# A change to a kernel

A Trainium2 kernel in raw Bass. Each change is traced through the code before it is run; then its result is given, and at the end why.

## The inputs

From the reference program:

~~~python
D_MODEL = 1024
BATCH = 1
SEQ = 1024
DEPTH = 1
DEC_BATCH = 8
DEC_SEQ = 4
PAST_LEN = 256
PAGE_SIZE = 128
A_HEADS = 4
A_DK = 128
A_DV = 128
A_WIDTH_K = A_HEADS * A_DK
A_WIDTH_V = A_HEADS * A_DV
HGRN_CHUNK = 64
SB_HEADS = 8
SB_HEAD_DIM = 64
SB_WIDTH = SB_HEADS * SB_HEAD_DIM
SB_BLOCK = 128
SB_BIAS_HI = -2.0
SB_BIAS_LO = -8.0
C_CH = 512
CONV_W = 31
D_FF = 4 * D_MODEL
N_BRANCH = 3
EPS = 1e-6
IN_SIZES = (A_WIDTH_K, A_WIDTH_K, A_WIDTH_V, A_WIDTH_V, SB_WIDTH, SB_WIDTH, SB_WIDTH, 2 * C_CH, N_BRANCH * D_MODEL)
IN_WIDTH = sum(IN_SIZES)
kernel_name = 'hgrn2_stickbreak_conformer_gated_hybrid_step'
_drawn_inputs = setup_inputs
def setup_inputs(seed: int = 0) -> dict:
    key = jax.random.key(seed)
    ks = jax.random.split(key, 32)
    f32 = jnp.float32
    n_pages = PAST_LEN // PAGE_SIZE
    n_used = DEC_BATCH * n_pages
    n_phys = (5 * n_used + 3) // 4
    nrm = lambda k, shape, s: (jax.random.normal(k, shape, f32) * s)
    gain = lambda k, shape: 1.0 + 0.05 * jax.random.normal(k, shape, f32)
    perm = jax.random.permutation(ks[5], n_phys)[:n_used]
    sb_bias = jnp.linspace(SB_BIAS_HI, SB_BIAS_LO, SB_HEADS, dtype=f32)[None, :] + nrm(ks[24], (DEPTH, SB_HEADS), 0.1)
    return {
        'x_prompt': nrm(ks[0], (BATCH, SEQ, D_MODEL), 1.0),
        'x_sample': nrm(ks[1], (DEC_BATCH, DEC_SEQ, D_MODEL), 1.0),
        'cache_k': nrm(ks[2], (DEPTH, n_phys, PAGE_SIZE, SB_HEADS, SB_HEAD_DIM), 1.0),
        'cache_v': nrm(ks[3], (DEPTH, n_phys, PAGE_SIZE, SB_HEADS, SB_HEAD_DIM), 1.0),
        'page_table': perm.reshape(DEC_BATCH, n_pages).astype(jnp.int32),
        'state_hgrn': nrm(ks[4], (DEPTH, DEC_BATCH, A_HEADS, A_DK, A_DV), 0.5),
        'state_conv': nrm(ks[6], (DEPTH, DEC_BATCH, CONV_W - 1, C_CH), 0.5),
        'g_pre_mix': gain(ks[7], (DEPTH, D_MODEL)),
        'g_post_mix': gain(ks[8], (DEPTH, D_MODEL)),
        'g_pre_ffn': gain(ks[9], (DEPTH, D_MODEL)),
        'g_post_ffn': gain(ks[10], (DEPTH, D_MODEL)),
        'w_in': nrm(ks[11], (DEPTH, D_MODEL, IN_WIDTH), D_MODEL ** -0.5),
        'hgrn_lb': nrm(ks[12], (DEPTH, A_WIDTH_K), 1.0),
        'a_norm': gain(ks[13], (DEPTH, A_DV)),
        'w_pa': nrm(ks[14], (DEPTH, A_WIDTH_V, D_MODEL), A_WIDTH_V ** -0.5),
        'w_pb': nrm(ks[15], (DEPTH, SB_WIDTH, D_MODEL), SB_WIDTH ** -0.5),
        'sb_bias': sb_bias,
        'conv_w': nrm(ks[16], (DEPTH, CONV_W, C_CH), CONV_W ** -0.5),
        'conv_b': nrm(ks[17], (DEPTH, C_CH), 0.02),
        'ln_g': gain(ks[18], (DEPTH, C_CH)),
        'ln_b': nrm(ks[19], (DEPTH, C_CH), 0.02),
        'w_pc': nrm(ks[20], (DEPTH, C_CH, D_MODEL), C_CH ** -0.5),
        'w_o': nrm(ks[21], (DEPTH, D_MODEL, D_MODEL), D_MODEL ** -0.5),
        'w_ff1': nrm(ks[22], (DEPTH, D_MODEL, D_FF), D_MODEL ** -0.5),
        'w_ff2': nrm(ks[23], (DEPTH, D_FF, D_MODEL), D_FF ** -0.5),
    }
def setup_inputs(seed=0):
    import zlib
    import numpy as np
    out = dict(_drawn_inputs(seed))
    spreads = {}
    factors = {'conv_b': 2.833, 'ln_b': 5.557}
    for name, (base, spread) in spreads.items():
        noise = np.random.default_rng([zlib.crc32(name.encode()), seed]).standard_normal(out[name].shape)
        drawn = base * np.exp(spread * noise) if base else spread * noise
        out[name] = __import__('jax').numpy.asarray(drawn.astype(out[name].dtype))
    for name, factor in factors.items():
        out[name] = (out[name] * factor).astype(out[name].dtype)
    return out
~~~

## The kernel

This version passes the check below. Parts that the changes do not touch are left out, as marked.

~~~python
from contextlib import ExitStack
import concourse.bass as bass
from concourse import mybir
F32 = mybir.dt.float32
F32R = mybir.dt.float32r
U8 = mybir.dt.uint8
I32 = mybir.dt.int32
ALU = mybir.AluOpType
ACT = mybir.ActivationFunctionType
P = 128
D = 1024
KD = D // P
TP, NSEQ, TS = 1024, 8, 4
T = TP + NSEQ * TS
G = 3
GW = T // G
NH = 4
DH = 64
PAST = 256
NPG = 2
CH = TP // P
SM = NSEQ * TS
CW = 31
PAD = CW - 1
FF = 4096
FCH = 8
EPS = 1e-6
SBK = PAST + SM
NEG_BIG = -1e30
ZMAX = 40.0
C_QA, C_FA, C_IA, C_GA, C_QB, C_KB, C_VB, C_UA, C_UG, C_GL = (
    0, 512, 1024, 1536, 2048, 2560, 3072, 3584, 4096, 4608)
PRE = 5
A_UNITS, B_UNITS = 8, 6
PER = A_UNITS + B_UNITS
GPG = 5
NGATE = 3 * KD
U2 = PRE + PER * NH - 1
LEVELS = (128, 64, 32, 16, 8, 4, 2)
NL = len(LEVELS)
PK = {}
# ... lines 42 to 47 left out
NPK = _at
A_Z, A_L, A_AT = (0, 1024, 2048), (3072, 4096), 5120
A_KS, A_VS, A_QPAD, A_QFULL, A_VT, A_ZS, A_LS, A_ATS = 6144, 8192, 10240, 10816, 10880, 12032, 12320, 12608
A_OB, A_U, A_US, A_ACC = 12832, 13888, 14944, 15216
B_T1, B_B, B_D, B_W, B_KK, B_ATT, B_QB, B_KD = 0, 1056, 2112, (3168, 4224), 5280, 6336, 7392, 8448
B_VA, B_KDT, B_S0, B_O, B_OSQ, B_RS = 9504, 10656, 11808, 12832, 13888, 14944
ARENA = A_ACC + T
class Signal:
    def __init__(self, sem, per, before=0):
        self.sem, self.per, self.before = sem, per, before
    def wait(self, eng, p, k):
        eng.wait_ge(*self.at(p, k))
    def at(self, p, k):
        return self.sem, p * self.per + (self.before + k)
class Chain:
    def __init__(self, eng, sem, start=0):
        self.eng, self.sem, self.n, self.start = eng, sem, 0, start
    def mark(self, ins):
        ins.then_inc(self.sem, 1)
        self.n += 1
    def wait(self):
        self.eng.wait_ge(self.sem, self.start + self.n)
    def link(self, ins):
        self.mark(ins)
        self.wait()
def build(nc, dr):
    ctx = ExitStack()
    with ctx:
        def sem(name):
            return ctx.enter_context(nc.semaphore(name))
        def sb(name, shape, dt, stack=ctx):
            return stack.enter_context(nc.sbuf_tensor(name, shape, dt))
        s_h = ExitStack()
        hh = sb("h_hi", [P, KD, T], F32R, s_h)
        hl = sb("h_lo", [P, KD, T], F32R, s_h)
# ... lines 83 to 86 left out
        ln_sum = sb("ln_sum", [P, T], F32)[:, :]
        ln_stat = sb("ln_stat", [P, T], F32)[:, :]
# ... lines 89 to 92 left out
        ones = sb("ones", [P, P], F32)
        pk = sb("params", [P, NPK], F32)
        eps = sb("eps", [P, 1], F32)
# ... lines 96 to 123 left out
        x4 = sb("x_again", [P, KD, T], F32, s4)
        acc4_gap = sb("gap4", [P, NH, T], F32, s4)
        mix = sb("mix", [P, KD, T], F32, s4)
# ... lines 127 to 138 left out
        ps = ctx.enter_context(nc.psum_tensor("psum", [P, 8, 512], F32))
        flat = ps[:, :, :].rearrange("p b n -> p (b n)")
        def bank(b, n=512, rows=slice(0, P)):
            return ps[rows, b, 0:n]
        def banks(b, n):
            return flat[:, 512 * b:512 * b + n]
        def A(off, n, rows=slice(0, P)):
            return ar[rows, off:off + n]
        def par(name, j=0, n=1):
            a = PK[name][0] + j
            return pk[:, a:a + n]
        ident = par("ident", 0, P)
        neg = par("neg", 0, P)
        xT = A(0, KD * T).rearrange("p (k t) -> p k t", k=KD)
# ... lines 153 to 155 left out
        S = lambda name, per=0, before=0: Signal(sem(name), per, before)
        const_in = sem("const_in")
        pages_in = sem("pages_in")
        x_in = [sem(f"x_in{f}") for f in range(KD)]
        ones_set = sem("ones_set")
# ... lines 161 to 217 left out
        ln_seq_v, ln_seq_a, ln_pe = sem("ln_vector"), sem("ln_scalar"), sem("ln_sums")
        o_hi_set, o_ready = sem("o_hi_set"), sem("o_split")
        y_free, gate_in = sem("y_read"), [sem(f"gate_in{j}") for j in range(2)]
        gate_ready, m_seq = sem("gate_ready"), sem("mixed_chain")
# ... lines 222 to 224 left out
        n4_sum, n4_rs = sem("norm_sum"), sem("norm_rstd")
        x1_seq = sem("x1_chain")
        x1_stored = sem("x1_stored")
        x1_ready = sem("x1_ready")
        h2_full, h2_hi = sem("h2_full"), sem("h2_hi")
        h2_ready = sem("h2_split")
        hid_relu, hid_sq, hid_hi, hid_ready = sem("hid_relu"), sem("hid_squared"), sem("hid_hi_set"), sem("hid_split")
        acc_added = sem("ff_added")
        y_seq, y_ready, y_stored = sem("y_chain"), [sem("y_ready_even"), sem("y_ready_odd")], sem("y_stored")
# ... lines 234 to 236 left out
        def wait_apart(eng, *waits):
            waits = [(s, v if isinstance(v, int) else nc.snap(v)) for s, v in waits]
            eng.wait_ge(ones_set, 1)
            for s, v in waits:
                eng.wait_ge(s, v)
# ... lines 242 to 246 left out
        A_COLS = (C_FA, None, C_QA, None, C_IA, None, C_GA, None)
        B_COLS = (C_KB, C_VB, C_QB, C_UA, C_UG, None)
        def gate_of(jj, more):
            if jj < A_UNITS:
                return jj // 2 if A_COLS[jj] is None else None
            if not more:
                return 4 + jj - A_UNITS
            return 4 if B_COLS[jj - A_UNITS] is None else None
        def cols_of(jj, p, more):
            g = gate_of(jj, more)
            if g is not None:
                return p * (GPG * P) + (g * P + C_GL)
            return p * P + (A_COLS[jj] if jj < A_UNITS else B_COLS[jj - A_UNITS] + P)
        def units(more):
            return PER if more else PER - 1
        def slot2(u):
            return u % 2, u // 2
        def load_unit2(sp, u, p, cols):
            s, n = slot2(u)
            if u >= 2:
                wait_apart(sp, (w_split, p * PER + (u - 1)))
            sp.dma_start(raw[:, s, :, :], w_in[:, :, bass.ds(cols, P)]).then_inc(w_landed[s], 16)
        def split_unit2(pool, u, p):
            s, n = slot2(u)
            over = [(unit_done, p * PER + (u - 1))] if u >= 2 else []
            wait_apart(pool, (w_landed[s], p * (8 * PER) + 16 * (n + 1)), *over)
            pool.tensor_copy(wh[:, s, :, :], raw[:, s, :, :]).then_inc(w_hi_set, 1)
            pool.wait_ge(w_hi_set, p * PER + (u + 1))
            pool.tensor_tensor(wl[:, s, :, :], raw[:, s, :, :], wh[:, s, :, :].bitcast(F32),
                               ALU.subtract).then_inc(w_split, 1)
        def load_unit3(sp, v, slot, src, kt):
            wait_apart(sp, (w_split, v + (U2 - 1)))
            sp.dma_start(raw[:, slot, 0:kt, :], src).then_inc(w_landed[slot], 16)
        def split_unit3(pool, v, slot, use, kt):
            wait_apart(pool, (w_landed[slot], (use + (U2 // 2 + 1)) * 16), (unit_done, v + (U2 - 1)))
            pool.tensor_copy(wh[:, slot, 0:kt, :], raw[:, slot, 0:kt, :]).then_inc(w_hi_set, 1)
            pool.wait_ge(w_hi_set, v + (U2 + 1))
            pool.tensor_tensor(wl[:, slot, 0:kt, :], raw[:, slot, 0:kt, :], wh[:, slot, 0:kt, :].bitcast(F32),
                               ALU.subtract).then_inc(w_split, 1)
        def product(pe, slot, ks, kt, xh, xl, b0):
            for k in ks:
                for w, x in ((wh, xh), (wh, xl), (wl, xh)):
                    for g in range(G):
                        mm = pe.matmul(ps[:, b0 + g, 0:GW], w[:, slot, k, :], x[:, k, g * GW:(g + 1) * GW],
                                       start=(k == 0 and w is wh and x is xh), stop=(k == kt - 1 and w is wl))
            return mm
        @block.sync
        def _(sp):
            sp.dma_start(pk[:, :], dr["params"]).then_inc(const_in, 16)
            sp.dma_start(mask_f, dr["masks"]).then_inc(const_in, 16)
            sp.dma_start(pages[:, :], dr["pages"]).then_inc(pages_in, 16)
            for f in range(KD):
                sp.dma_start(xT[:, f, :], dr["xT"][f * P:(f + 1) * P, :]).then_inc(x_in[f], 16)
            for u in range(PRE):
                load_unit2(sp, u, 0, B_COLS[u])
            for jj in range(3):
# ... lines 303 to 309 left out
            def branch_weights(x, i, j):
                load_unit3(sp, i * 2 + (8 * x + j), j, w_p[BRANCH[x]][:, :, bass.ds(i * (2 * P) + j * P, P)], NH)
            def branch_gate(x, i, j):
                wait_apart(sp, (y_free, i * 2 + (8 * x + j + 1)))
                sp.dma_start(gs[:, j, :], dr["g_d"][bass.ds(i * (2 * P) + (BRANCH[x] * D + j * P), P), :])\
                    .then_inc(gate_in[j], 16)
# ... lines 316 to 326 left out
                def store_gate(jj):
                    g = gate_of(jj, more)
                    wait_apart(sp, staged.at(p, jj + 1))
                    sp.dma_start(dr["g_d"][bass.ds(p * (GPG * P) + g * P, P), :], gl[:, g % 2, :])\
                        .then_inc(gl_stored[g % 2].sem, 16)
# ... lines 332 to 402 left out
            for x, src, dst in ((2, "c_d", cf), (1, "oa_d", of)):
                sp.dma_start(dst[:, :, :], dr[src].rearrange("(k p) t -> p k t", p=P)).then_inc(of_in[x], 16)
            for x in range(3):
                with sp.Fori(0 if x else 1, 4) as i:
# ... lines 407 to 413 left out
            sp.wait_ge(unit_done, U2 + 24)
            sp.dma_start(x4[:, :, :], dr["xT"].rearrange("(k p) t -> p k t", p=P)).then_inc(x4_in, 16)
            with sp.Fori(0, FCH) as c:
                for j in range(4):
# ... lines 418 to 426 left out
        def _(pool):
            for u in range(PRE):
                split_unit2(pool, u, 0)
            with pool.Fori(0, NH - 1) as p:
                for jj in range(PER):
                    split_unit2(pool, PRE + jj, p)
            for jj in range(PER - 1):
                split_unit2(pool, PRE + jj, NH - 1)
            with pool.Fori(0, 12) as n:
                split_unit3(pool, n * 2, 0, n, NH)
                split_unit3(pool, n * 2 + 1, 1, n, NH)
            with pool.Fori(12, 16) as n:
                split_unit3(pool, n * 2, 0, n, KD)
                split_unit3(pool, n * 2 + 1, 1, n, KD)
            with pool.Fori(0, FCH) as c:
                for j in range(12):
                    split_unit3(pool, c * 12 + (32 + j), j % 2, c * 6 + (16 + j // 2), KD if j < 4 else NH)
            pool.wait_ge(x5_in, 16)
            for f in range(1, KD, 2):
                pool.wait_ge(y_seq, f + 1)
                pool.tensor_tensor(acc[:, f, :], acc[:, f, :], hl[:, f, :].bitcast(F32), ALU.add)\
                    .then_inc(y_ready[1], 1)
        @block.tensor
        def _(pe):
            def unit_part(u, p, ks):
                if 0 in ks:
                    pe.wait_ge(w_split, p * PER + (u + 1))
                    if u:
                        pe.wait_ge(staged.sem, p * PER + u)
                mm = product(pe, u % 2, ks, KD, hh, hl, 0)
                if KD - 1 in ks:
                    mm.then_inc(unit_done, 1)
            def square_sum(sq, b0, f):
                for g in range(G):
                    mm = pe.matmul(ps[:, b0 + g, 0:GW], ones[:, :], sq[:, g * GW:(g + 1) * GW],
                                   start=(f == 0), stop=(f == KD - 1))
                return mm
# ... lines 464 to 491 left out
            def turn_a(p, i):
                a_ready.wait(pe, p, i + 1)
                if i:
                    at_ready.wait(pe, p, i)
                if i == 8:
                    os_read.wait(pe, p, 1)
                for kb in range(i // 2 + 1):
                    mm = pe.transpose(banks(5, 1024)[:, kb * P:(kb + 1) * P], zb[i % 3][:, kb * P:(kb + 1) * P], ident)
                mm.then_inc(t_done.sem, 1)
            def values(p, i):
                qb, e = divmod(i, 2)
                at_ready.wait(pe, p, i + 1)
                if e == 0 and qb:
                    o_read.wait(pe, p, qb)
                for kb in range(qb + 1):
                    mm = pe.matmul(ps[DH * e:DH * e + DH, 7, (qb % 4) * P:(qb % 4 + 1) * P],
                                   vtok[:, kb, DH * e:DH * e + DH], atv[:, kb * P:(kb + 1) * P],
                                   start=(kb == 0), stop=(kb == qb))
                mm.then_inc(av_done.sem, 1)
            def sample_scores(p):
                ks_in.wait(pe, p, 32 * NSEQ * NPG)
                q_pad.wait(pe, p, 1)
                for b in range(NSEQ):
                    pe.matmul(ps[0:64, 4, 0:PAST], A(A_QPAD + 64 * b, 64), ksv[:, b, :],
                              start=(b == 0), stop=(b == NSEQ - 1))
                pe.matmul(ps[0:64, 4, PAST:SBK], A(A_QFULL, 64), kT[:, TP:T], start=True, stop=True)\
                    .then_inc(zs_ready.sem, 1)
            def sample_turn(p):
                wait_apart(pe, as_ready.at(p, 1))
                for j in range(2):
                    pe.transpose(ps[:, 6, 64 * j:64 * j + 64], A(A_ZS + P * j, P, slice(0, 64)), ident[0:64, 0:64])
                pe.transpose(ps[0:SM, 6, 128:192], A(A_ZS + PAST, SM, slice(0, 64)), ident[0:64, 0:64])\
                    .then_inc(ts_done.sem, 1)
            def sample_values(p):
                ats_ready.wait(pe, p, 1)
                pe.matmul(ps[:, 6, 256:320], vtok[0:SM, 8, :], ats[0:SM, 2, :], start=True, stop=False,
                          skip_group_check=True)
                for b in range(NSEQ):
                    for g in range(NPG):
                        mm = pe.matmul(ps[:, 6, 256 + 8 * b:264 + 8 * b], vsv[:, b, g, :], ats[:, g, 8 * b:8 * b + 8],
                                       start=False, stop=(b == NSEQ - 1 and g == NPG - 1), skip_group_check=True)
                mm.then_inc(os_done.sem, 1)
# ... lines 534 to 538 left out
            def turn9(src, b0):
                for c in range(CH):
                    pe.transpose(banks(b0, 1024)[:, c * P:(c + 1) * P], src[:, c * P:(c + 1) * P], ident)
                return pe.transpose(ps[0:SM, 7, 0:P], src[:, TP:T], ident)
            def level_product(p, idx, left, right, b0, sample):
                for c in range(CH):
                    mm = pe.matmul(banks(b0, 1024)[:, c * P:(c + 1) * P], left[:, c * P:(c + 1) * P],
                                   right[:, c * P:(c + 1) * P], start=True, stop=True)
                if sample:
                    mm = pe.matmul(ps[0:SM, 7, 0:SM], left[:, TP:T], right[:, TP:T], start=True, stop=True)
                mm.then_inc(lev_done.sem, 1)
            def group(p, more):
                def half(jj, h):
                    if jj < units(more):
                        unit_part(PRE + jj, p, range(4 * h, 4 * h + 4))
                def half_b(s):
                    half(A_UNITS + s // 2, s % 2)
# ... lines 556 to 630 left out
                group(p, True)
            group(NH - 1, False)
            def ln_sums(r):
                for g in range(G):
                    pe.wait_ge(ln_seq_v, LN_V[r])
                    if LN_A[r * G + g]:
                        pe.wait_ge(ln_seq_a, LN_A[r * G + g])
                    pe.matmul(ps[:, 6 + (r * G + g) % 2, 0:GW], ones[:, :], ln_sum[:, g * GW:(g + 1) * GW],
                              start=True, stop=True).then_inc(ln_pe, 1)
            def branch_units(x, i):
                for j in range(2):
                    pe.wait_ge(w_split, i * 2 + (U2 + 8 * x + j + 1))
                    pe.wait_ge(y_free, i * 2 + (8 * x + j + 1))
                    for k in range(NH):
                        if j == 0:
                            pe.wait_ge(o_ready, 4 * x + k + 1)
                        mm = product(pe, j, (k,), NH, oh, ol, 3 * j)
                    mm.then_inc(unit_done, 1)
            pe.wait_ge(staged.sem, U2)
            branch_units(0, 0)
            ln_sums(0)
            with pe.Fori(1, 4) as i:
                branch_units(0, i)
            ln_sums(1)
            for x in (1, 2):
                with pe.Fori(0, 4) as i:
                    branch_units(x, i)
            def wo_unit(i, j, first):
                pe.wait_ge(w_split, i * 2 + (U2 + 24 + j + 1))
                if not first:
                    pe.wait_ge(mix_read, i * 2 + (j - 1))
                if first and j == 0:
                    pe.wait_ge(y_free, 25)
                    for k in range(KD):
                        pe.wait_ge(m_ready, k + 1)
                        mm = product(pe, j, (k,), KD, hh, hl, 0)
                else:
                    if first:
                        pe.wait_ge(y_free, 26)
                    mm = product(pe, j, range(KD), KD, hh, hl, 3 * j)
                mm.then_inc(unit_done, 1)
            wo_unit(0, 0, True)
            wo_unit(0, 1, True)
            with pe.Fori(1, 4) as i:
                wo_unit(i, 0, False)
                wo_unit(i, 1, False)
            def norm_sum(src, value, sem_in, sem_out):
                pe.wait_ge(sem_in, value)
                for g in range(G):
                    mm = pe.matmul(ps[:, g, 0:GW], ones[:, :], src[:, g * GW:(g + 1) * GW], start=True, stop=True)
                mm.then_inc(sem_out, 1)
# ... lines 682 to 688 left out
            with pe.Fori(0, FCH) as c:
                for j in range(4):
# ... lines 691 to 694 left out
                        pe.wait_ge(hid_relu, c * 4 + (j - 1))
                    for k in range(KD):
                        if j == 0:
                            pe.wait_ge(h2_ready, k + 1)
                        mm = product(pe, j % 2, (k,), KD, hh, hl, 3 * (j % 2))
                    mm.then_inc(unit_done, 1)
                for j in range(8):
# ... lines 702 to 710 left out
                    mm.then_inc(unit_done, 1)
            pe.wait_ge(acc_added, 8 * FCH + 2)
            norm_sum(ss5, KD, fin_ss, n4_sum)
        @block.scalar
        def _(act):
            IDN = ACT.Identity
            lnexp = lambda: act.preload_act_table_set("natural_log_exp_and_others")
            lnexp()
            for f in range(KD):
                act.wait_ge(x_in[f], 16)
                if f >= 2:
                    act.wait_ge(x_summed, f - 1)
                act.activation(sq1[:, f % 2, :], xT[:, f, :], ACT.Square).then_inc(x_squared, 1)
            act.wait_ge(x_summed, KD)
            act.wait_ge(ones_set, 2)
            psg = lambda b0: ps[:, b0:b0 + G, 0:GW]
            v3 = lambda ap: ap.rearrange("p (g t) -> p g t", g=G)
            act.activation(v3(rs1), psg(3), ACT.Ln, bias=eps[:, 0:1], scale=1.0 / D).then_inc(a_seq, 1)
            act.wait_ge(a_seq, 1)
            act.activation(rs1, rs1, ACT.Exp, scale=-0.5).then_inc(h_rstd, 1)
            for f in range(KD):
                act.wait_ge(h_full, f + 1)
                act.activation(hh[:, f, :], xT[:, f, :], ACT.Copy).then_inc(h_hi_set, 1)
            def stage(u, p, dst, scale=None):
                act.wait_ge(unit_done, p * PER + (u + 1))
                ins = (act.activation(v3(dst), psg(0), ACT.Copy) if scale is None else
                       act.activation(v3(dst), psg(0), ACT.Copy, scale=scale))
                ins.then_inc(staged.sem, 1)
            B_DST = ((kT[:, :], None), (vT[:, :], None), (qT[:, :], DH ** -0.5), (ua[:, :], None), (ug[:, :], None))
            A_DST = (fT[:, :], qA[:, :], iT[:, :], gA[:, :])
            def gate_conv():
                act.activation(ug[:, :], ug[:, :], ACT.Sigmoid).then_inc(ug_sig.sem, 1)
                lnexp()
# ... lines 744 to 747 left out
            def stage_unit(jj, p, more):
                g = gate_of(jj, more)
                if jj >= units(more):
                    return
                if g is not None:
                    if g >= 2:
                        gl_stored[g % 2].wait(act, p, 16 * (g // 2))
                    stage(PRE + jj, p, gl[:, g % 2, :])
                elif jj < A_UNITS:
                    stage(PRE + jj, p, A_DST[jj // 2])
                else:
                    stage(PRE + jj, p, *B_DST[jj - A_UNITS])
# ... lines 760 to 763 left out
            CHAIN_A = 3
            def group(p, more):
                ch = Chain(act, a_seq, p * CHAIN_A + 1)
                v_turned.wait(act, p, 1)
                act.activation(vtok[:, 0:1024], banks(5, 1024), ACT.Copy)
                act.activation(vtok[0:SM, 1024:1152], ps[0:SM, 7, 0:P], ACT.Copy).then_inc(v_staged.sem, 1)
                now_set.wait(act, p, 2)
                for s in range(20):
# ... lines 772 to 837 left out
                ch.link(act.activation(t1, t1, ACT.Exp, scale=-1.0))
                act.activation(t1, t1, ACT.Ln, bias=1.0).then_inc(t1_ready.sem, 1)
                arg_ready.wait(act, p, 16)
                act.activation(A(B_W[0], T), qA[:, :], ACT.Sigmoid)
                act.activation(A(B_W[1], T), gA[:, :], ACT.Sigmoid)
                act.activation(A(B_KK, T), fT[:, :], ACT.Sigmoid, scale=-1.0).then_inc(sig_ready.sem, 1)
                lnexp()
                ia_turned.wait(act, p, 1)
                os_read.wait(act, p, 1)
                act.activation(A(B_VA, 1024), banks(5, 1024), ACT.Copy)
                act.activation(A(B_VA + 1024, P, slice(0, SM)), ps[0:SM, 7, 0:P], ACT.Copy).then_inc(va_staged.sem, 1)
                b_ready.wait(act, p, 1)
                act.activation(A(B_QB, T), A(B_B, T), ACT.Exp).then_inc(eb_ready.sem, 1)
                qk_ready.wait(act, p, 1)
                if more:
                    kv_stored.wait(act, p, 32)
                    u_ready.wait(act, p, 1)
                for j in range(NL):
# ... lines 856 to 858 left out
                    n = T if LEVELS[j] <= TS else TP
                    act.activation(A(B_W[j % 2], n), A(B_D, n), ACT.Exp).then_inc(wexp.sem, 1)
                    if j in (0, 2, 4):
                        stage_unit(A_UNITS + j // 2, p, more)
                dk_ready.wait(act, p, 1)
                act.activation(A(B_KD, T), A(B_D, T), ACT.Exp).then_inc(dk_exp.sem, 1)
                stage_unit(A_UNITS + 3, p, more)
                kd_turned.wait(act, p, 1)
# ... lines 867 to 876 left out
                act.activation(A(B_O, T), banks(5, T), ACT.Copy)
                act.activation(A(B_OSQ, T), banks(5, T), ACT.Square).then_inc(osq_ready.sem, 1)
                n_done.wait(act, p, 1)
                ins = act.activation(A(B_RS, T), banks(3, T), ACT.Ln, bias=eps[:, 0:1], scale=1.0 / P)
                ins.then_inc(n_read.sem, 1)
                n_read.wait(act, p, 1)
                act.activation(A(B_RS, T), A(B_RS, T), ACT.Exp, scale=-0.5).then_inc(rs_ready.sem, 1)
                stage_unit(A_UNITS + 5, p, more)
                if more:
# ... lines 886 to 891 left out
                group(p, True)
            group(NH - 1, False)
            def ln_step(v):
                if v in (2, 8):
                    for g in range(G):
                        act.wait_ge(ln_pe, (G if v == 8 else 0) + g + 1)
                        out, src = ln_stat[:, g * GW:(g + 1) * GW], ps[:, 6 + (g + (G if v == 8 else 0)) % 2, 0:GW]
                        if v == 2:
                            act.activation(out, src, ACT.Copy, scale=1.0 / 512).then_inc(ln_seq_a, 1)
                        else:
                            if g == 0:
                                lnexp()
                            act.activation(out, src, ACT.Ln, bias=eps[:, 0:1], scale=1.0 / 512).then_inc(ln_seq_a, 1)
                    if v == 8:
                        act.wait_ge(ln_seq_a, 10)
                        act.activation(ln_stat, ln_stat, ACT.Exp, scale=-0.5).then_inc(ln_seq_a, 1)
                if v in (4, 5):
                    act.wait_ge(ln_seq_v, 5 if v == 4 else 7)
                    for k in ((0, 1) if v == 4 else (2, 3)):
                        act.activation(csq[:, k, :], cf[:, k, :], ACT.Square).then_inc(ln_seq_a, 1)
                if v in (10, 11):
                    act.wait_ge(ln_seq_v, 12 if v == 10 else 14)
                    for k in ((0, 1) if v == 10 else (2, 3)):
                        act.activation(cf[:, k, :], cf[:, k, :], IDN, bias=par("ln_b", k), scale=par("ln_g", k))\
                            .then_inc(ln_seq_a, 1)
                if v in (12, 13):
                    act.wait_ge(ln_seq_a, 13 if v == 12 else 15)
                    for k in ((0, 1) if v == 12 else (2, 3)):
                        act.activation(csq[:, k, :], cf[:, k, :], ACT.Sigmoid).then_inc(ln_seq_a, 1)
            for x, src in enumerate((bf, of, cf)):
                act.wait_ge(of_in[x], 16)
                if x:
                    act.wait_ge(unit_done, U2 + 8 * x)
                if x == 2:
                    act.wait_ge(ln_seq_v, LN_DONE)
                for k in range(NH):
                    act.activation(oh[:, k, :], src[:, k, :], ACT.Copy).then_inc(o_hi_set, 1)
                if x < 2:
                    for v in range(8 * x, 8 * x + 8):
# ... lines 931 to 940 left out
            for k in range(KD):
                act.wait_ge(m_seq, 8 + k + 1)
                act.activation(hh[:, k, :], mm_[:, k, :], ACT.Copy).then_inc(m_hi_set, 1)
            act.wait_ge(m_ready, KD)
            for cb in range(KD):
# ... lines 946 to 950 left out
            def rstd(dst, k):
                act.wait_ge(n4_sum, k)
                ins = act.activation(v3(dst), psg(0), ACT.Ln, bias=eps[:, 0:1], scale=1.0 / D)
                ins.then_inc(mix_sq, 1)
                act.wait_ge(mix_sq, k)
                act.activation(dst, dst, ACT.Exp, scale=-0.5).then_inc(n4_rs, 1)
            rstd(sq4[:, :], 1)
            for f in range(KD):
                act.wait_ge(x1_ready, f + 1)
                act.activation(mix[:, f, :], x4[:, f, :], ACT.Square).then_inc(x_squared, 1)
                act.dma_start(dr["x1_d"][f * P:(f + 1) * P, :], x4[:, f, :]).then_inc(x1_stored, 16)
            rstd(sq4[:, :], 2)
            for f in range(KD):
                act.wait_ge(h2_full, f + 1)
                act.activation(hh[:, f, :], mix[:, f, :], ACT.Copy).then_inc(h2_hi, 1)
            act.wait_ge(h2_ready, KD)
            act.wait_ge(x1_stored, 16 * KD)
            def ff_chunk(c):
                for j in range(4):
                    act.wait_ge(unit_done, c * 12 + (U2 + 32 + j + 1))
                    if j >= 2:
                        act.wait_ge(hid_ready, c * 4 + (j - 1))
                    act.activation(v3(hid[:, j % 2, :]), psg(3 * (j % 2)), ACT.Relu).then_inc(hid_relu, 1)
                    act.wait_ge(hid_sq, c * 4 + (j + 1))
                    act.activation(fh[:, j, :], hid[:, j % 2, :], ACT.Copy).then_inc(hid_hi, 1)
            with act.Fori(0, FCH - 1) as c:
                ff_chunk(c)
            ff_chunk(FCH - 1)
            act.wait_ge(unit_done, U2 + 32 + 12 * (FCH - 1) + 4)
            act.dma_start(hl[:, :, :].bitcast(F32), dr["x1_d"].rearrange("(k p) t -> p k t", p=P)).then_inc(x5_in, 16)
            for f in range(KD):
                act.wait_ge(acc_added, 8 * (FCH - 1) + 2 + f + 1)
                if f:
                    act.wait_ge(fin_ss, f)
# ... lines 985 to 987 left out
        def _(dve):
            v3 = lambda ap: ap.rearrange("p (g t) -> p g t", g=G)
            psg = lambda b0: ps[:, b0:b0 + G, 0:GW]
            dve.memset(ones[:, :], 1.0).then_inc(ones_set, 1)
            dve.memset(eps[:, :], EPS).then_inc(ones_set, 1)
            dve.memset(cwp[:, 0:1], 0.0).then_inc(oa_stored.sem, 1)
            dve.wait_ge(const_in, 32)
# ... lines 995 to 1009 left out
            def group(p, more):
# ... lines 1011 to 1100 left out
                def blocks(ap, size):
                    n = T if size <= TS else TP
                    return ap[:, 0:n].rearrange("p (n c) -> p n c", c=size)
                def diff(j):
                    size = LEVELS[j]
                    half = size // 2
                    bb, dd = blocks(Bt, size), blocks(Dt, size)
                    nb = bb.shape[1]
                    mid = bb[:, :, half - 1:half].broadcast_to([P, nb, half])
                    dve.tensor_tensor(dd[:, :, half:], bb[:, :, half:], mid, ALU.subtract)
                    dve.tensor_tensor(dd[:, :, 0:half], mid, bb[:, :, 0:half], ALU.subtract).then_inc(dsub.sem, 1)
# ... lines 1112 to 1175 left out
                um_done.wait(dve, p, 1)
                dve.tensor_tensor(A(B_W[0], 1024), A(B_W[0], 1024), banks(3, 1024), ALU.add).then_inc(s0_new.sem, 1)
                rs_ready.wait(dve, p, 1)
                ch.link(dve.scalar_tensor_tensor(A(B_O, T), A(B_O, T), par("a_norm"), A(B_RS, T), ALU.mult, ALU.mult))
# ... lines 1180 to 1185 left out
            group(NH - 1, False)
            def add_up(src, k):
                if k == 1:
                    dve.tensor_tensor(ln_sum, src[:, 0, :], src[:, 1, :], ALU.add).then_inc(ln_seq_v, 1)
                else:
                    dve.tensor_tensor(ln_sum, ln_sum, src[:, k, :], ALU.add).then_inc(ln_seq_v, 1)
            def ln_step(v):
                if v in (3, 4):
                    dve.wait_ge(ln_seq_a, 3)
                    for k in ((0, 1) if v == 3 else (2, 3)):
                        dve.tensor_tensor(cf[:, k, :], cf[:, k, :], ln_stat, ALU.subtract).then_inc(ln_seq_v, 1)
                if v == 5:
                    dve.wait_ge(ln_seq_a, 5)
                    add_up(csq, 1)
                if v == 6:
                    dve.wait_ge(ln_seq_a, 7)
                    for k in (2, 3):
                        dve.wait_ge(ln_seq_v, LN_CENTER + k - 1)
                        add_up(csq, k)
                if v in (9, 10):
                    dve.wait_ge(ln_seq_a, 11)
                    for k in ((0, 1) if v == 9 else (2, 3)):
                        dve.tensor_tensor(cf[:, k, :], cf[:, k, :], ln_stat, ALU.mult).then_inc(ln_seq_v, 1)
                if v in (13, 14):
                    dve.wait_ge(ln_seq_a, 17 if v == 13 else 19)
                    for k in ((0, 1) if v == 13 else (2, 3)):
                        dve.tensor_tensor(cf[:, k, :], cf[:, k, :], csq[:, k, :], ALU.mult).then_inc(ln_seq_v, 1)
            def gated(v, j, mt, first, m):
                dve.wait_ge(unit_done, v + (U2 + 1))
                dve.wait_ge(gate_ready, v + 1)
                if first:
                    dve.tensor_tensor(v3(mt), psg(3 * j), v3(gs[:, j, :]), ALU.mult).then_inc(y_free, 1)
                else:
                    dve.tensor_tensor(v3(tm[:, :]), psg(3 * j), v3(gs[:, j, :]), ALU.mult).then_inc(y_free, 1)
                    dve.wait_ge(y_free, v + 3)
                    dve.tensor_tensor(mt, mt, tm[:, :], ALU.add).then_inc(m_seq, 1)
                    dve.wait_ge(m_seq, m + 1)
            for x, src in enumerate((bf, of, cf)):
# ... lines 1224 to 1227 left out
                if x == 0:
# ... lines 1229 to 1231 left out
                    for k in (1, 2, 3):
                        if k > 1:
                            dve.wait_ge(ln_seq_v, k - 1)
                        add_up(cf, k)
                if x < 2:
# ... lines 1237 to 1244 left out
            for k in range(KD):
                dve.wait_ge(m_hi_set, k + 1)
                dve.tensor_tensor(hl[:, k, :], mm_[:, k, :], hh[:, k, :].bitcast(F32), ALU.subtract).then_inc(m_ready, 1)
            for f in range(KD):
                dve.wait_ge(mix_read, f + 1)
                if f == 0:
                    dve.tensor_copy(ss4[:, :], sq4[:, :]).then_inc(sq_used, 1)
                else:
                    dve.wait_ge(sq_used, f)
                    dve.tensor_tensor(ss4[:, :], ss4[:, :], sq4[:, :], ALU.add).then_inc(sq_used, 1)
            dve.wait_ge(n4_rs, 1)
            dve.wait_ge(x4_in, 16)
            xs = 0
            for f in range(KD):
                dve.scalar_tensor_tensor(mix[:, f, :], mix[:, f, :], par("g_post_mix", f), sq4[:, :],
                                         ALU.mult, ALU.mult).then_inc(x1_seq, 1)
                dve.wait_ge(x1_seq, f + 1)
                dve.tensor_tensor(x4[:, f, :], x4[:, f, :], mix[:, f, :], ALU.add).then_inc(x1_ready, 1)
            dve.wait_ge(n4_rs, 2)
            dve.memset(ss4[:, 0:2], 0.0).then_inc(acc_added, 2)
            for f in range(KD):
                dve.scalar_tensor_tensor(mix[:, f, :], x4[:, f, :], par("g_pre_ffn", f), sq4[:, :],
                                         ALU.mult, ALU.mult).then_inc(h2_full, 1)
                if f:
                    dve.wait_ge(h2_hi, f)
                    dve.tensor_tensor(hl[:, f - 1, :], mix[:, f - 1, :], hh[:, f - 1, :].bitcast(F32), ALU.subtract)\
                        .then_inc(h2_ready, 1)
            dve.wait_ge(h2_hi, KD)
            dve.tensor_tensor(hl[:, KD - 1, :], mix[:, KD - 1, :], hh[:, KD - 1, :].bitcast(F32), ALU.subtract)\
                .then_inc(h2_ready, 1)
            dve.wait_ge(h2_ready, KD)
            dve.wait_ge(x1_stored, 16 * KD)
            def ff_chunk(c, first=False, last=False):
                for j in range(4):
                    h = hid[:, j % 2, :]
                    dve.wait_ge(hid_relu, c * 4 + (j + 1))
                    dve.tensor_tensor(h, h, h, ALU.mult).then_inc(hid_sq, 1)
                    dve.wait_ge(hid_hi, c * 4 + (j + 1))
                    dve.tensor_tensor(fl[:, j, :], h, fh[:, j, :].bitcast(F32), ALU.subtract).then_inc(hid_ready, 1)
                for j in range(8):
                    dve.wait_ge(unit_done, c * 12 + (U2 + 36 + j + 1))
                    if first:
                        dve.tensor_copy(v3(acc[:, j, :]), psg(3 * (j % 2))).then_inc(acc_added, 1)
                    else:
                        dve.wait_ge(acc_added, c * 8 + (j - 8 + 3))
                        dve.tensor_tensor(v3(acc[:, j, :]), v3(acc[:, j, :]), psg(3 * (j % 2)), ALU.add)\
                            .then_inc(acc_added, 1)
                    if last and j:
                        ff_square(j - 1)
            def ff_square(f):
                dve.wait_ge(fin_sq, f + 1)
                if f == 0:
                    dve.tensor_copy(ss5[:, :], sq5[:, :]).then_inc(fin_ss, 1)
                else:
                    dve.wait_ge(fin_ss, f)
                    dve.tensor_tensor(ss5[:, :], ss5[:, :], sq5[:, :], ALU.add).then_inc(fin_ss, 1)
            ff_chunk(0, first=True)
            with dve.Fori(1, FCH - 1) as c:
# ... lines 1303 to 1314 left out
BRANCH = (1, 0, 2)
LN_V = (3, 10)
LN_CENTER, LN_SCALED, LN_DONE = 7, 14, 18
CHAIN_V = 127
LN_A = (None, None, 1, 3, 3, 8)
_PARAMS = ("g_pre_mix", "g_post_mix", "g_pre_ffn", "g_post_ffn")
def kernel(**inputs):
    import numpy as np
# ... lines 1323 to 1327 left out
    def cols(v):
        return v.reshape(-1, P).T
# ... lines 1330 to 1343 left out
    bias = x["sb_bias"][0]
# ... lines 1345 to 1366 left out
    dr, arrays = {}, {}
    for n, a in ins.items():
        a = np.ascontiguousarray(a)
        arrays[f"in_{n}"] = a
        dr[n] = nc.dram_tensor(f"in_{n}", a.shape, _mybir.dt.from_np(a.dtype), kind="ExternalInput").ap()
    for n, shape in outs.items():
        dr[n] = nc.dram_tensor(f"out_{n}", shape, _mybir.dt.float32, kind="ExternalOutput").ap()
    for n, rows in (("oa_d", NH * P), ("ob_d", NH * P), ("c_d", NH * P), ("x1_d", D), ("g_d", NGATE * P)):
        dr[n] = nc.dram_tensor(n, (rows, T), _mybir.dt.float32, kind="Internal").ap()
# ... lines 1376 to 1391 left out
~~~

## The check

Each version is built for the chip and then run in the instruction-level simulator with its race detector on. The run must end, and the outputs must be finite and agree with the reference within bounds. A version can fail by a data race, a semaphore race, a deadlock, NaN or inf, wrong values, a read of memory that it has not written, or a refusal by the build. The simulator fills memory that was never written with NaN and refuses most reads of bytes that still belong to an earlier tile. The race detector takes semaphore waits and drains, with what follows from them, as order. Queue order serves between TensorE's matmuls and transposes, except in the row-tile case below; on another engine it does not order a compute instruction's write after an earlier compute instruction's read, whatever the distance. It also counts as data races, when nothing orders them, two engines on one PSUM bank and 32-partition quadrant, reads included; two matmuls from different row tiles of one tiling mode into one bank and quadrant; and two Pool instructions in which different Q7 cores both read or both write the same 16 partitions, the cores being counted from each operand's start partition. A wait on an engine's compute instruction covers its earlier compute instructions. Most reads of SBUF or PSUM bytes last written under another tensor's name are refused, padding included.

## Change 1, to the kernel above

~~~diff
--- before.py
+++ after.py
@@ -225,9 +225,9 @@
         n4_sum, n4_rs = sem("norm_sum"), sem("norm_rstd")
         x1_seq = sem("x1_chain")
         x1_stored = sem("x1_stored")
-        x1_ready = sem("x1_ready")
+        x1_ready = [sem("x1_ready_even"), sem("x1_ready_odd")]
         h2_full, h2_hi = sem("h2_full"), sem("h2_hi")
-        h2_ready = sem("h2_split")
+        h2_ready = [sem("h2_split_even"), sem("h2_split_odd")]
         hid_relu, hid_sq, hid_hi, hid_ready = sem("hid_relu"), sem("hid_squared"), sem("hid_hi_set"), sem("hid_split")
         acc_added = sem("ff_added")
         y_seq, y_ready, y_stored = sem("y_chain"), [sem("y_ready_even"), sem("y_ready_odd")], sem("y_stored")
@@ -292,11 +292,11 @@
             return mm
         @block.sync
         def _(sp):
+            for f in range(KD):
+                sp.dma_start(xT[:, f, :], dr["xT"][f * P:(f + 1) * P, :]).then_inc(x_in[f], 16)
             sp.dma_start(pk[:, :], dr["params"]).then_inc(const_in, 16)
             sp.dma_start(mask_f, dr["masks"]).then_inc(const_in, 16)
             sp.dma_start(pages[:, :], dr["pages"]).then_inc(pages_in, 16)
-            for f in range(KD):
-                sp.dma_start(xT[:, f, :], dr["xT"][f * P:(f + 1) * P, :]).then_inc(x_in[f], 16)
             for u in range(PRE):
                 load_unit2(sp, u, 0, B_COLS[u])
             for jj in range(3):
@@ -438,9 +438,20 @@
             with pool.Fori(12, 16) as n:
                 split_unit3(pool, n * 2, 0, n, KD)
                 split_unit3(pool, n * 2 + 1, 1, n, KD)
-            with pool.Fori(0, FCH) as c:
-                for j in range(12):
+            def split_ff(c, js):
+                for j in js:
                     split_unit3(pool, c * 12 + (32 + j), j % 2, c * 6 + (16 + j // 2), KD if j < 4 else NH)
+            split_ff(0, (0, 1))
+            for f in range(1, KD, 2):
+                pool.wait_ge(x1_seq, f + 1)
+                pool.tensor_tensor(x4[:, f, :], x4[:, f, :], mix[:, f, :], ALU.add).then_inc(x1_ready[1], 1)
+            for f in range(1, KD, 2):
+                pool.wait_ge(h2_hi, f + 1)
+                pool.tensor_tensor(hl[:, f, :], mix[:, f, :], hh[:, f, :].bitcast(F32), ALU.subtract)\
+                    .then_inc(h2_ready[1], 1)
+            split_ff(0, range(2, 12))
+            with pool.Fori(1, FCH) as c:
+                split_ff(c, range(12))
             pool.wait_ge(x5_in, 16)
             for f in range(1, KD, 2):
                 pool.wait_ge(y_seq, f + 1)
@@ -631,12 +642,12 @@
                 group(p, True)
             group(NH - 1, False)
             def ln_sums(r):
-                for g in range(G):
-                    pe.wait_ge(ln_seq_v, LN_V[r])
-                    if LN_A[r * G + g]:
-                        pe.wait_ge(ln_seq_a, LN_A[r * G + g])
-                    pe.matmul(ps[:, 6 + (r * G + g) % 2, 0:GW], ones[:, :], ln_sum[:, g * GW:(g + 1) * GW],
-                              start=True, stop=True).then_inc(ln_pe, 1)
+                pe.wait_ge(ln_seq_v, LN_V[r])
+                if r:
+                    pe.wait_ge(ln_seq_a, 2)
+                for out, a in ((ps[:, 6, :], 0), (ps[:, 7, :], 512), (ps[:, 2, GW:GW + SM], TP)):
+                    mm = pe.matmul(out, ones[:, :], ln_sum[:, a:a + out.shape[1]], start=True, stop=True)
+                mm.then_inc(ln_pe, 1)
             def branch_units(x, i):
                 for j in range(2):
                     pe.wait_ge(w_split, i * 2 + (U2 + 8 * x + j + 1))
@@ -647,14 +658,17 @@
                         mm = product(pe, j, (k,), NH, oh, ol, 3 * j)
                     mm.then_inc(unit_done, 1)
             pe.wait_ge(staged.sem, U2)
-            branch_units(0, 0)
+            with pe.Fori(0, 2) as i:
+                branch_units(0, i)
             ln_sums(0)
+            with pe.Fori(2, 4) as i:
+                branch_units(0, i)
+            branch_units(1, 0)
+            ln_sums(1)
             with pe.Fori(1, 4) as i:
-                branch_units(0, i)
-            ln_sums(1)
-            for x in (1, 2):
-                with pe.Fori(0, 4) as i:
-                    branch_units(x, i)
+                branch_units(1, i)
+            with pe.Fori(0, 4) as i:
+                branch_units(2, i)
             def wo_unit(i, j, first):
                 pe.wait_ge(w_split, i * 2 + (U2 + 24 + j + 1))
                 if not first:
@@ -695,7 +709,7 @@
                         pe.wait_ge(hid_relu, c * 4 + (j - 1))
                     for k in range(KD):
                         if j == 0:
-                            pe.wait_ge(h2_ready, k + 1)
+                            pe.wait_ge(h2_ready[k % 2], k // 2 + 1)
                         mm = product(pe, j % 2, (k,), KD, hh, hl, 3 * (j % 2))
                     mm.then_inc(unit_done, 1)
                 for j in range(8):
@@ -892,31 +906,30 @@
                 group(p, True)
             group(NH - 1, False)
             def ln_step(v):
-                if v in (2, 8):
-                    for g in range(G):
-                        act.wait_ge(ln_pe, (G if v == 8 else 0) + g + 1)
-                        out, src = ln_stat[:, g * GW:(g + 1) * GW], ps[:, 6 + (g + (G if v == 8 else 0)) % 2, 0:GW]
-                        if v == 2:
-                            act.activation(out, src, ACT.Copy, scale=1.0 / 512).then_inc(ln_seq_a, 1)
-                        else:
-                            if g == 0:
-                                lnexp()
-                            act.activation(out, src, ACT.Ln, bias=eps[:, 0:1], scale=1.0 / 512).then_inc(ln_seq_a, 1)
-                    if v == 8:
-                        act.wait_ge(ln_seq_a, 10)
-                        act.activation(ln_stat, ln_stat, ACT.Exp, scale=-0.5).then_inc(ln_seq_a, 1)
-                if v in (4, 5):
-                    act.wait_ge(ln_seq_v, 5 if v == 4 else 7)
-                    for k in ((0, 1) if v == 4 else (2, 3)):
+                parts = ((ln_stat[:, 0:TP], banks(6, TP)), (ln_stat[:, TP:T], ps[:, 2, GW:GW + SM]))
+                if v == 4:
+                    act.wait_ge(ln_pe, 1)
+                    for out, src in parts:
+                        act.activation(out, src, ACT.Copy, scale=1.0 / 512).then_inc(ln_seq_a, 1)
+                if v in (6, 7):
+                    act.wait_ge(ln_seq_v, 5 if v == 6 else 7)
+                    for k in ((0, 1) if v == 6 else (2, 3)):
                         act.activation(csq[:, k, :], cf[:, k, :], ACT.Square).then_inc(ln_seq_a, 1)
-                if v in (10, 11):
-                    act.wait_ge(ln_seq_v, 12 if v == 10 else 14)
-                    for k in ((0, 1) if v == 10 else (2, 3)):
+                if v == 10:
+                    act.wait_ge(ln_pe, 2)
+                    lnexp()
+                    for out, src in parts:
+                        act.activation(out, src, ACT.Ln, bias=eps[:, 0:1], scale=1.0 / 512).then_inc(ln_seq_a, 1)
+                    act.wait_ge(ln_seq_a, 8)
+                    act.activation(ln_stat, ln_stat, ACT.Exp, scale=-0.5).then_inc(ln_seq_a, 1)
+                if v == 12:
+                    act.wait_ge(ln_seq_v, LN_SCALED)
+                    for k in range(NH):
                         act.activation(cf[:, k, :], cf[:, k, :], IDN, bias=par("ln_b", k), scale=par("ln_g", k))\
                             .then_inc(ln_seq_a, 1)
-                if v in (12, 13):
-                    act.wait_ge(ln_seq_a, 13 if v == 12 else 15)
-                    for k in ((0, 1) if v == 12 else (2, 3)):
+                if v == 13:
+                    for k in range(NH):
+                        act.wait_ge(ln_seq_a, 10 + k)
                         act.activation(csq[:, k, :], cf[:, k, :], ACT.Sigmoid).then_inc(ln_seq_a, 1)
             for x, src in enumerate((bf, of, cf)):
                 act.wait_ge(of_in[x], 16)
@@ -956,14 +969,15 @@
                 act.activation(dst, dst, ACT.Exp, scale=-0.5).then_inc(n4_rs, 1)
             rstd(sq4[:, :], 1)
             for f in range(KD):
-                act.wait_ge(x1_ready, f + 1)
+                act.wait_ge(x1_ready[f % 2], f // 2 + 1)
                 act.activation(mix[:, f, :], x4[:, f, :], ACT.Square).then_inc(x_squared, 1)
                 act.dma_start(dr["x1_d"][f * P:(f + 1) * P, :], x4[:, f, :]).then_inc(x1_stored, 16)
             rstd(sq4[:, :], 2)
             for f in range(KD):
                 act.wait_ge(h2_full, f + 1)
                 act.activation(hh[:, f, :], mix[:, f, :], ACT.Copy).then_inc(h2_hi, 1)
-            act.wait_ge(h2_ready, KD)
+            for b in range(2):
+                act.wait_ge(h2_ready[b], KD // 2)
             act.wait_ge(x1_stored, 16 * KD)
             def ff_chunk(c):
                 for j in range(4):
@@ -1190,25 +1204,25 @@
                 else:
                     dve.tensor_tensor(ln_sum, ln_sum, src[:, k, :], ALU.add).then_inc(ln_seq_v, 1)
             def ln_step(v):
-                if v in (3, 4):
-                    dve.wait_ge(ln_seq_a, 3)
-                    for k in ((0, 1) if v == 3 else (2, 3)):
+                if v in (5, 6):
+                    dve.wait_ge(ln_seq_a, 2)
+                    for k in ((0, 1) if v == 5 else (2, 3)):
                         dve.tensor_tensor(cf[:, k, :], cf[:, k, :], ln_stat, ALU.subtract).then_inc(ln_seq_v, 1)
-                if v == 5:
-                    dve.wait_ge(ln_seq_a, 5)
+                if v == 7:
+                    dve.wait_ge(ln_seq_a, 4)
                     add_up(csq, 1)
-                if v == 6:
-                    dve.wait_ge(ln_seq_a, 7)
+                if v == 8:
+                    dve.wait_ge(ln_seq_a, 6)
                     for k in (2, 3):
                         dve.wait_ge(ln_seq_v, LN_CENTER + k - 1)
                         add_up(csq, k)
-                if v in (9, 10):
-                    dve.wait_ge(ln_seq_a, 11)
-                    for k in ((0, 1) if v == 9 else (2, 3)):
+                if v == 11:
+                    dve.wait_ge(ln_seq_a, 9)
+                    for k in range(NH):
                         dve.tensor_tensor(cf[:, k, :], cf[:, k, :], ln_stat, ALU.mult).then_inc(ln_seq_v, 1)
-                if v in (13, 14):
-                    dve.wait_ge(ln_seq_a, 17 if v == 13 else 19)
-                    for k in ((0, 1) if v == 13 else (2, 3)):
+                if v in (14, 15):
+                    dve.wait_ge(ln_seq_a, 15 if v == 14 else 17)
+                    for k in ((0, 1) if v == 14 else (2, 3)):
                         dve.tensor_tensor(cf[:, k, :], cf[:, k, :], csq[:, k, :], ALU.mult).then_inc(ln_seq_v, 1)
             def gated(v, j, mt, first, m):
                 dve.wait_ge(unit_done, v + (U2 + 1))
@@ -1258,21 +1272,21 @@
             for f in range(KD):
                 dve.scalar_tensor_tensor(mix[:, f, :], mix[:, f, :], par("g_post_mix", f), sq4[:, :],
                                          ALU.mult, ALU.mult).then_inc(x1_seq, 1)
-                dve.wait_ge(x1_seq, f + 1)
-                dve.tensor_tensor(x4[:, f, :], x4[:, f, :], mix[:, f, :], ALU.add).then_inc(x1_ready, 1)
+                if f % 2 == 0:
+                    dve.wait_ge(x1_seq, f + 1)
+                    dve.tensor_tensor(x4[:, f, :], x4[:, f, :], mix[:, f, :], ALU.add).then_inc(x1_ready[0], 1)
             dve.wait_ge(n4_rs, 2)
             dve.memset(ss4[:, 0:2], 0.0).then_inc(acc_added, 2)
+            dve.wait_ge(x1_ready[1], KD // 2)
             for f in range(KD):
                 dve.scalar_tensor_tensor(mix[:, f, :], x4[:, f, :], par("g_pre_ffn", f), sq4[:, :],
                                          ALU.mult, ALU.mult).then_inc(h2_full, 1)
-                if f:
+                if f % 2:
                     dve.wait_ge(h2_hi, f)
                     dve.tensor_tensor(hl[:, f - 1, :], mix[:, f - 1, :], hh[:, f - 1, :].bitcast(F32), ALU.subtract)\
-                        .then_inc(h2_ready, 1)
-            dve.wait_ge(h2_hi, KD)
-            dve.tensor_tensor(hl[:, KD - 1, :], mix[:, KD - 1, :], hh[:, KD - 1, :].bitcast(F32), ALU.subtract)\
-                .then_inc(h2_ready, 1)
-            dve.wait_ge(h2_ready, KD)
+                        .then_inc(h2_ready[0], 1)
+            for b in range(2):
+                dve.wait_ge(h2_ready[b], KD // 2)
             dve.wait_ge(x1_stored, 16 * KD)
             def ff_chunk(c, first=False, last=False):
                 for j in range(4):
@@ -1316,7 +1330,6 @@
 LN_V = (3, 10)
 LN_CENTER, LN_SCALED, LN_DONE = 7, 14, 18
 CHAIN_V = 127
-LN_A = (None, None, 1, 3, 3, 8)
 _PARAMS = ("g_pre_mix", "g_post_mix", "g_pre_ffn", "g_post_ffn")
 def kernel(**inputs):
     import numpy as np
~~~

### Trace

1. The diff, in order.
   - `x1_ready` and `h2_ready` each become a pair of semaphores, even and odd.
   - Sync loads `xT` before params, masks and pages.
   - Pool gets `split_ff`, the odd-`f` adds into `x4`, and the odd-`f` subtractions into `hl`.
   - `ln_sums`: three matmuls into bank 6 (512 columns), bank 7 (512) and bank 2 columns `GW:GW+SM`, with one `ln_pe` increment. `ln_sums(0)` moves after i=1 of branch 0, `ln_sums(1)` after `branch_units(1, 0)`.
   - PE waits on `h2_ready[k % 2]`.
   - ACT `ln_step` is renumbered and reads `banks(6, TP)` and bank 2.
   - ACT waits on the paired semaphores.
   - DVE `ln_step` is renumbered with new `ln_seq_a` values.
   - DVE does only the even `x4` adds and `hl` subtractions.
   - `LN_A` is removed.

2. Load order at the start. Each `xT` slice has its own `x_in[f]`, and `const_in` still reaches 32 from the same two DMAs. The count is unchanged, and the destinations are disjoint parts of the arena or other tensors as far as printed. Closed.

3. Pool's `x4` part. DVE waits for `x4_in` before its first `x1_seq`, so `pool.wait_ge(x1_seq, f + 1)` carries both the loaded `x4` and the written `mix[:, f]`. For f=1 the value is 2, and for f=7 it is 8. ACT squares into `mix[:, f]` after `x1_ready[f % 2] >= f // 2 + 1`: f=7 needs 4 on the odd semaphore, which is Pool's fourth add. DVE reads all of `x4` after `x1_ready[1] >= 4`; its own even adds are covered through ACT's squares and `n4_rs >= 2`. Operands are SBUF float32, which GpSimd may use. Closed by the waits.

4. `hl` part. Pool waits `h2_hi >= f + 1`, so `hh[:, f]` is written, and `mix[:, f]` before it through `h2_full`. DVE at odd f waits `h2_hi >= f` and subtracts f-1: at f=1 slice 0, at f=7 slice 6. That gives four increments per semaphore. PE at k=7 asks 4 on the odd one, at k=6 asks 4 on the even one. The final waits ask `KD // 2` = 4. Closed.

5. Can Pool stall? `split_ff(0, (0, 1))` waits `unit_done` U2+31 and U2+32, which are wo units. The adds need DVE after `n4_rs >= 1`, which needs no later split. Splits 34 onward follow the subtractions; PE needs split 34 only for the third FF unit. The split order stays 32, 33, 34, ..., so `w_hi_set` and `w_split` counts hold. No cycle.

6. Counts in the layer norm. `ln_seq_a`: v=4 gives 2, v=6 gives 4, v=7 gives 6, v=10 gives 8 and then 9 with Exp, v=12 gives 13, v=13 gives 17. DVE asks 2, 4, 6, 9, 15, 17. `ln_seq_v`: 3 from `add_up`, 5 and 7 after v=5 and 6, 8 at v=7, 10 at v=8, 14 at v=11, 18 at the end. These match `LN_V`, `LN_CENTER`, `LN_SCALED` and `LN_DONE`. PE's `ln_seq_a >= 2` in round 1 orders ACT's round-0 bank reads before the rewrite. `ln_sum` is rewritten at v=7 after `ln_seq_a >= 4`, hence after `ln_pe` 1. Values and counts agree.

7. Shapes. GW = 1056 / 3 = 352 and SM = 32. Banks 6 and 7 take columns 0 to 1023 of `ln_sum`, and bank 2 columns 352 to 383 take 1024 to 1055. Each matmul output stays within one bank, the limit in the Trainium skill's PSUM page. The product uses columns 0 to 351 of bank 2, so bytes do not overlap. Bits: a `start=True` clears the whole bank's bits, but no group is open in bank 2 between PE units, so sums stay right.

8. Question: who else uses bank 2 around `ln_sums(0)`? Even units write banks 0 to 2 (`3 * j` with j=0), and `gated` for j=0 reads `psg(0)`, banks 0 to 2. After `gated(v)`, `y_free` is v+3, as `dve.wait_ge(y_free, v + 3)` says, and `y_free, 25` for the first wo unit agrees with it. PE's unit v waits `y_free >= v + 1`, thus for `gated(v - 2)`.
   - PE runs units 0, 1, 2, 3 and then `ln_sums(0)`. Its newest DVE wait from the unit loop is `y_free >= 4`, which is `gated(1)`.
   - `gated(2)` reads bank 2 after `unit_done >= U2 + 3` and would be known done at `y_free >= 5`.
   - `ln_sums(0)` waits only `ln_seq_v >= 3`. Those three increments come from `add_up(cf, k)` in the printed `if x == 0` block, ahead of the branch's gated work.
   So the matmul into bank 2 and DVE's read of bank 2 for unit 2 have no order.

9. Question: is ACT's read of bank 2 ordered with the following units? `ln_step(4)` waits `ln_pe >= 1`, then reads `ps[:, 2, GW:GW + SM]`. PE goes on to `branch_units(0, 2)`: unit 4 waits `w_split >= U2 + 5`, `y_free >= 5` and `o_ready >= 1..4`, then writes banks 0 to 2. `y_free >= 5` covers `gated(2)` and its `gate_ready >= 3`; neither requires ACT's `ln_step(4)`. Pool's split of unit 4 waits weights and `unit_done >= U2 + 3`, not `ln_seq_a`. Thus PE's product may write bank 2 while ACT reads it. The first PE wait on `ln_seq_a` is in `ln_sums(1)`, several units later. The disjoint columns do not help: the PSUM page says accesses of two engines to one bank and quadrant collide even at disjoint columns.

10. Round 1, briefly. `ln_seq_v >= 10` comes from DVE's `ln_step(8)`; its place relative to `gated(8)` is in left-out lines. ACT's read at v=10 has the same weakness: PE's unit 10 waits `y_free >= 11`, which is `gated(8)`, and nothing for `ln_step(10)`.

11. Left-out lines in the sync and ACT loops could add order only through `w_split`, `y_free` or `o_ready`. The sync gate load for unit 4 waits `y_free >= 5`, again DVE only. The old sums used banks 6 and 7 alone, apart from units in 0 to 5, so this exposure comes with the change.

12. Forecast: the counts, values and progress hold, while bank 2 is shared by the row-sum tail and the even branch units without a wait. Among the unordered pairs are ACT's read against unit 4, and `ln_sums(0)` against `gated(2)`. A detector that follows waits should report a PSUM bank conflict first.

Verdict before the run: it fails with a data race (chance of passing: 5 in 100).

### Result

The version failed with a data race.

~~~text
PsumBankConflict: PSUM bank conflict (core 0): PE WRITE(psum) and the earlier DVE READ(psum) both use PSUM bank 2, partitions 0-31, and nothing orders them: the earlier instruction is DVE instruction #920 and engine PE is only synchronized with DVE instructions through #919.
Prior Instruction I-9215 : DVE TensorTensor wait:S[gate_ready]>=3 out=[dt.float32@mixed_set+2112:[[8448, 128], [1, 1056]]] in=[dt.float32@psum_set:[[4096, 128], [512, 3], [1, 352]], dt.float32@gates_set:[[2112, 128], [1, 1056]]] op=AluOpType.mult  update:S[y_read]++1
Current Instruction I-5551 :  PE Matmult out=[dt.float32@psum_set+1376:[[4096, 128], [1, 32]]] in=[dt.float32@ln_sum_set+1024:[[1056, 128], [1, 32]], dt.float32@ones_set:[[128, 128], [1, 128]]] start_tensor_calc=True stop_tensor_calc=True tile_size=(128, 128) tile_position=(0, 0)  update:S[ln_sums]++1
~~~

## Trying a fix

Step 8 found this: DVE #920, with `gate_ready`>=3, is `gated(2)`; PE knows only #919, yet writes bank 2. The repair also orders steps 9 and 10: earlier gated reads before the sums, and ACT's tail reads before units 4 and 10. Banks 6 and 7 are full.

~~~diff
--- before.py
+++ after.py
@@ -644,4 +644,5 @@
             def ln_sums(r):
                 pe.wait_ge(ln_seq_v, LN_V[r])
+                pe.wait_ge(y_free, 11 if r else 5)
                 if r:
                     pe.wait_ge(ln_seq_a, 2)
@@ -649,4 +650,5 @@
                     mm = pe.matmul(out, ones[:, :], ln_sum[:, a:a + out.shape[1]], start=True, stop=True)
                 mm.then_inc(ln_pe, 1)
+                pe.wait_ge(ln_seq_a, 8 if r else 2)
             def branch_units(x, i):
                 for j in range(2):
~~~

`y_free` 5 and 11 cover `gated(2)` and `gated(8)`; `ln_seq_a` 2 and 8 cover ACT's bank-2 read in each round, before the next even unit. The new risk is a deadlock: ACT must reach `ln_step(4)` and `ln_step(10)` without unit 4 or 10. The gate loads for those steps need only `gated(2)` and `gated(8)`, so progress is likely, though the ACT and DVE loop bodies are left out. Chance of passing: 86 in 100.

The patched version passed the check.

The pass confirms that the waits end the reported conflict and that neither new wait deadlocks. It does not show that each hunk was needed; the patched version was not run on a chip. This is a cure, with the three-matmul sums kept. It orders more than bank 2 needs: unit 4 or 10 now also waits for ACT's read of banks 6 and 7, which those units do not touch, and the bank 6 and 7 matmuls wait for the gated read too. The `if r:` wait for 2 is now redundant.

## Why change 1 failed

The deciding rule is the check's, and the Trainium skill's PSUM page has it too: two engines on one bank and 32-partition quadrant collide, even at disjoint columns. Before the change the sums used only banks 6 and 7, which the branch units leave alone, and `LN_A` ordered their reuse.

On a chip. By the PSUM page, an overlap raises `PSUM_COLLISION` and mostly gives the reader wrong data, so a chip can be harmed when timing makes the two meet. Not run.

The trace in hindsight. Step 8 decided it and holds. Its placing of the `add_up(cf, k)` increments before the gated work rests on a block partly left out, and the message fits it. Step 9's pair follows from the printed waits: the wait of unit 4 for `y_free` does not require ACT's read. Step 10 leans on a loop that is left out. No run reported either pair, and the patched version orders both, so its pass does not show whether each would have been reported alone.

To carry over. When a small matmul result moves into spare columns of a PSUM bank that other work uses, find for every access to that bank from another engine in the same 32-partition quadrants the wait that orders it, both before the new write and between the new result's read and the next access by another engine, since disjoint columns give no protection.
